# A change to a kernel

A Trainium2 kernel in raw Bass. Each change is traced through the code before it is run; then its result is given, and at the end why.

## The inputs

From the reference program:

~~~python
D_MODEL = 1024
BATCH = 1
SEQ = 256
DEPTH = 2
HEAD_DIM = 64
D_MIX = D_MODEL
POOL_WIDTH = D_MIX // 4
POOL_WINDOWS = (2, 4, 8, 16)
POOL_GROUP = POOL_WIDTH // len(POOL_WINDOWS)
MOBA_WIDTH = D_MIX // 4
MOBA_HEADS = MOBA_WIDTH // HEAD_DIM
MOBA_BLOCK = 256
MOBA_TOPK = 3
MOBA_QCHUNK = 32
DIL_WIDTH = D_MIX // 4
DIL_HEADS = DIL_WIDTH // HEAD_DIM
DILATIONS = ((128, 1), (512, 4), (2048, 16))
CONV_WIDTH = D_MIX - POOL_WIDTH - MOBA_WIDTH - DIL_WIDTH
CONV_KERNEL = 31
ROPE_THETA = 500000.0
ROPE_DIMS = HEAD_DIM // 4
D_FF = 2816
RMS_EPS = 1e-6
LN_EPS = 1e-5
NEG_INF = -1e30
OFF_POOL = 0
OFF_MOBA = OFF_POOL + POOL_WIDTH
OFF_DIL = OFF_MOBA + 3 * MOBA_WIDTH
OFF_CONV = OFF_DIL + 3 * DIL_WIDTH
D_IN = OFF_CONV + 2 * CONV_WIDTH
GRID_W = 64
CTX_LEN = 256
EPS = 1e-6
NEG_INF_2 = -1e30
MIX_WIDTH = D_MODEL
A_GROUPS = 4
A_CHUNK = 128
A_WIDTH = MIX_WIDTH // 2
A_GDIM = A_WIDTH // A_GROUPS
B_HEADS = 8
B_WIDTH = MIX_WIDTH - A_WIDTH
B_HDIM = B_WIDTH // B_HEADS
def setup_inputs(seed=0):
    out = dict(first_inputs(seed))
    for name, value in second_inputs(seed + 1).items():
        if name != "x":
            out[name + "_2"] = value
    return out
def setup_inputs(seed=0):
    import zlib
    import numpy as np
    out = dict(_drawn_inputs(seed))
    spreads = {}
    factors = {'conv_b': 6.396,
     'conv_ln_b': 8.0,
     'a_b_s_2': 3.235,
     'a_v_g_2': 5.624,
     'b_rpb_2': 6.343,
     'c_q_g_2': 8.0,
     'c_k_g_2': 8.0,
     'conv_b_2': 5.417}
    for name, (base, spread) in spreads.items():
        noise = np.random.default_rng([zlib.crc32(name.encode()), seed]).standard_normal(out[name].shape)
        drawn = base * np.exp(spread * noise) if base else spread * noise
        out[name] = __import__('jax').numpy.asarray(drawn.astype(out[name].dtype))
    for name, factor in factors.items():
        out[name] = (out[name] * factor).astype(out[name].dtype)
    return out
~~~

## The kernel

This version passes the check below. Parts that the changes do not touch are left out, as marked.

~~~python
from contextlib import ExitStack
import numpy as np
import concourse.bass as bass
from concourse import mybir
F = mybir.dt.float32
R = mybir.dt.float32r
I32 = mybir.dt.int32
ACT = mybir.ActivationFunctionType
ALU = mybir.AluOpType
AX = mybir.AxisListType.X
MUL, ADD, SUB = ALU.mult, ALU.add, ALU.subtract
DEPTH = 2
# ... lines 13 to 22 left out
    at, out = 0, {}
# ... lines 24 to 27 left out
class Signal:
    def __init__(self, sem, step):
        self.sem, self.step, self.count, self.at, self.known = sem, step, 0, {}, False
    def tick(self, key):
        self.count += self.step
        self.also(key)
        return self.sem, self.step
    def also(self, key):
        if not self.known:
            self.at[key] = self.count
# ... lines 38 to 71 left out
def program(nc, a, out):
    with ExitStack() as ctx:
# ... lines 74 to 78 left out
        X = sb("X", [128, 2, 8, 256])
        xx = sb("xx", [128, 2, 8, 512], R)
        xh, xl = xx[:, 0, :, :], xx[:, 1, :, :]
# ... lines 82 to 101 left out
        ps = [ctx.enter_context(nc.psum_tensor(f"ps{i}", [128, 512], F)) for i in range(8)]
# ... lines 103 to 115 left out
        gain_in = {key: signal("gain_in_" + "".join(map(str, key)), 16) for key in
                   ("final", ("m", 0, 0), ("m", 0, 1), ("f", 0, 0), ("f", 0, 1), ("m", 1, 0))}
        product = signal("product")
        w_high, x_high, squared, rooted = (signal(n) for n in ("w_high", "x_high", "squared", "rooted"))
# ... lines 120 to 122 left out
        w_low, x_low, summed, scaled = (signal(n) for n in ("w_low", "x_low", "summed", "scaled"))
        normed, hidden, resid, tapped = (signal(n) for n in ("normed", "hidden", "resid", "tapped"))
# ... lines 125 to 127 left out
        y_out, shifted_low = (signal(n) for n in ("y_out", "shifted_low"))
# ... lines 129 to 131 left out
        def const(name):
            i, n = ca_at[name]
            return ca[:, i:i + n]
# ... lines 135 to 140 left out
        def v(name, k=0, n=1):
            i = v_at[name][0] + k
            return vec[:, i:i + n]
        def f32(ap):
            return ap.bitcast(F)
# ... lines 146 to 149 left out
        def T(i):
            return tmp[:, i, :]
        def mcol(l, c, k, s):
            return mod[:, l, 8 * c + k, s:s + 1]
        def stream(b, s):
            return X[:, s, 2 * b:2 * b + 2, :]
        order = weight_order()
        unit = {nj: u for u, nj in enumerate(order)}
# ... lines 158 to 164 stand in the diff
            given_to.setdefault(now, []).append(u)
            last[p] = u
            if name == "w_out":
                last[3] = u
        def wide(t, u):
            if place[u] == 3:
                return (xh if t is wh else xl)[:, :, 256:512]
# ... lines 172 to 176 left out
        def mix_at(k):
            if k in (2, 3, 6, 7):
                return xh[:, k, 256:512], xl[:, k, 256:512]
            n, at = (k // 4, 256 * (k % 4))
            return hh[:, n, at:at + 256], hl[:, n, at:at + 256]
        def out_both(k, lo):
            return xh[:, k, lo:lo + 256], xl[:, k, lo:lo + 256]
        def by_token(t):
            return t.rearrange("p (t f) -> p t f", t=2)
        def half_of(t, b):
            return t[:, b % 2, 512 * (b // 2):512 * (b // 2) + 512]
        def piece(b):
            return half_of(Xt, b)
        Xs = [by_token(X[:, q, :, :].rearrange("p k n -> p (k n)")) for q in range(2)]
        Ys = [by_token(big[:, 2048 * q:2048 * q + 2048]) for q in range(2)]
        def bound(q, what):
# ... lines 193 to 198 stand in the diff
            return resid[prev, b if prev[0] != "mix" else b // 2 * 2 + 1]
        before = {("mix", 0): ("ffn1", 0), ("ffn2", 0): ("mix", 0), ("ffn1", 1): ("ffn2", 0), ("mix", 1): ("ffn1", 1),
                  ("ffn2", 1): ("mix", 1), ("final", 0, 0): ("ffn2", 1)}
        def gain(s, k):
            return v({"mix": "mix_norm"}.get(s[0], s[0] + "_norm"), 8 * s[1] + k)
        def ada_buf(f):
# ... lines 205 to 239 left out
        gain_rows = {"final": (T(4), T(5)), ("m", 0, 0): (T(4), T(5)), ("m", 0, 1): (aux[:, 0, :], aux[:, 1, :]),
# ... lines 241 to 263 left out
        class Heads:
# ... lines 265 to 275 left out
            def bank(self, h, q):
                return self.sbank[2 * q + h % 2] if self.banks2(h) else self.sbank[h % 2]
            def score(self, h, q):
                W, off = self.heads[h]["W"][q], 0 if self.banks2(h) else 256 * q
# ... lines 280 to 301 left out
        class Attention:
# ... lines 303 to 318 left out
            def bank(self, u, i):
# ... lines 320 to 403 left out
        def tensor(pe):
            freed = {}
            def claim(b):
                if b in freed:
                    pe.wait_ge(*freed[b])
            def mm(o, lhsT, rhs, start, stop):
                return pe.matmul(o, lhsT, rhs, start=start, stop=stop, skip_group_check=True)
            def mm3(o, lh, ll, rh, rl, start, stop):
                mm(o, ll, rh, start, False)
                mm(o, lh, rl, False, False)
                return mm(o, lh, rh, False, stop)
            def x_cols(k, lo, n):
                return xh[:, k, lo:lo + n], xl[:, k, lo:lo + n]
            def w_cols(u, k, lo, n):
                return wide(wh, u)[:, k, lo:lo + n], wide(wl, u)[:, k, lo:lo + n]
# ... lines 419 to 440 left out
            def halves(u, banks, key, x_waits=None, aside={}):
# ... lines 442 to 446 left out
                for n, (k, c) in enumerate(steps):
# ... lines 448 to 454 left out
                    W, L = w_cols(u, k, 128 * c, 128)
# ... lines 456 to 460 left out
            def tokens(u, banks, keys, tiles, x_waits=None, together=False, aside={}, last=True, source=None):
# ... lines 462 to 467 left out
                for n, (k, i) in enumerate(steps):
# ... lines 469 to 476 left out
                    hi, lo_ = (x[:, 128 * i:128 * i + 128] for x in source(k)) if source else x_cols(k, 128 * tiles[i], 128)
# ... lines 478 to 563 left out
            def bound_turn(B, *ps_):
                for p in ps_:
                    b = turn_bank[B][p]
                    claim(b)
                    pe.wait_ge(*normed[norm_of(B), p // 2 * 2 + 1])
                    for t in range(2):
                        for c in range(2):
                            m = pe.transpose(ps[b][:, 256 * c + 128 * t:256 * c + 128 * t + 128],
                                             Ys[B[2]][:, t, 256 * p + 128 * c:256 * p + 128 * c + 128], const("ident"))
                    m.then_inc(*product.tick((norm_of(B), "turn", p)))
                    freed[b] = x_low[norm_of(B), p]
# ... lines 575 to 819 left out
            def out_proj(l, name, streams, x_waits, aside):
                order_ = [(0, q) for q in streams] + [(j, q) for q in streams for j in (1, 2, 3)]
                for n, (j, q) in enumerate(order_):
                    B = ("m", l, q)
                    tokens(unit[name, j], [n], [(B, "y", j)], (2 * q, 2 * q + 1), x_waits[q] if j == 0 else None, False,
                           aside.get((j, q), {}), last=q == streams[-1])
                    freed[n] = y_out[B, j]
            def even():
# ... lines 828 to 831 left out
                tokens(u[2], [0], [("even", "va", 2, 1)], (2, 3), xw[1], True,
                       last=False)
# ... lines 834 to 875 left out
                waits = [[[mixed["even", "x", k]] if k < 4 else [x_low["even", "o", 4 * q + k - 4]] for k in range(8)]
                         for q in range(2)]
                out_proj(0, "w_out_ab", (0, 1), waits, {
                    (2, 1): {10: lambda: bound_turn(B[0], 0, 1), 14: lambda: bound_turn(B[0], 2, 3)}})
            def conv_ffn(l, streams, first_aside, down_aside):
# ... lines 881 to 887 left out
                for n, q in enumerate(streams):
                    for i in range(2):
# ... lines 890 to 892 left out
                        xw = [[x_low[(("m", l, q), 1), k // 2]] for k in range(8)]
                        last = n == len(streams) - 1
                        chunks(u, first_banks[i], keys if last else ctx_keys, 256, xw if i == 0 else None, True, 256 * q,
                               first_aside.get((q, i), {}), at=(256 * q, n == 0) if len(streams) > 1 else None, last=last)
                for i in range(2):
                    for c, b in enumerate(first_banks[i]):
                        freed[b] = tapped[s, i, 0, c]
                for j in range(1, 11):
                    for i in range(2):
                        bs = banks()
                        chunks(unit["w_up", 22 * l + 11 * i + j], bs, [(s, "up", i, j, c) for c in range(len(bs))], N)
# ... lines 904 to 909 stand in the diff
                u = [unit["w_qkv", j] for j in range(6)]
                xw = [[[x_low[(P[q], 1), k // 2]] for k in range(8)] for q in range(2)]
                chunks(u[0], [0], [("odd", "q", 0)], 256, xw[0], True, 0)
                freed[0] = copied["odd", "q", 0]
                chunks(u[1], [1], [("odd", "q", 1)], 256, None, True, 0)
                freed[1] = copied["odd", "q", 1]
                chunks(u[4], [6, 7], [("odd", "k main", c) for c in range(2)], 256, None, True, 0,
                       {0: lambda: bound_turn(P[1], 0, 1), 6: lambda: bound_turn(P[1], 2, 3)}, at=(0, True), last=False)
                chunks(u[4], [6, 7], [("odd", "k", c) for c in range(2)], 256, xw[1], True, 256, at=(256, False))
                freed[6], freed[7] = copied["odd", "k raw", 0], copied["odd", "k raw", 1]
                def root(x, t, b, at):
                    pe.wait_ge(*squared["odd", x])
                    if at == 0:
                        claim(b)
                    for n in range(4):
                        m = mm(ps[b][:, at + 2 * n:at + 2 * n + 2], T(t)[:, 128 * n:128 * n + 128], const("headcols"),
                               True, True)
                    m.then_inc(*product.tick(("odd", "root", x)))
                    freed[b] = rooted["odd", x]
                def scale(x, t, b):
                    claim(b)
                    pe.wait_ge(*scaled["odd", x])
# ... lines 932 to 934 left out
                    m.then_inc(*product.tick(("odd", "scale", x)))
                    freed[b] = normed["odd", x]
                def turn(x, t, b, lo, n):
                    if lo == 0:
                        claim(b)
                    pe.wait_ge(*normed["odd", x])
                    mm(ps[b][:, lo:lo + n], const("rope2"), T(t)[:, 0:n], True, True).then_inc(
# ... lines 942 to 951 left out
                def step2():
                    turn("k0", 0, 6, 0, 256)
                    turn("k1", 1, 6, 256, 256)
                    scale("q0", 2, 7)
                    scale("q1", 3, 3)
                    root("q2", 4, 2, 0)
                def step3():
                    turn("q0", 2, 6, 0, 512)
                    turn("q1", 3, 7, 0, 512)
                    scale("q2", 4, 0)
                    root("q3", 0, 1, 0)
                def step4():
                    turn("q2", 4, 6, 0, 512)
                    scale("q3", 0, 0)
                def step5():
                    turn("q3", 0, 7, 0, 512)
                chunks(u[2], [4], [("odd", "q", 2)], 256, aside={3: step0, 11: step1})
                freed[4] = copied["odd", "q", 2]
                chunks(u[3], [5], [("odd", "q", 3)], 256, aside={3: step2})
                freed[5] = copied["odd", "q", 3]
                tokens(u[5], [2, 3], [("odd", "v", 0), ("odd", "v", 1)], (0, 1, 2, 3),
                       aside={1: step3, 9: step4, 17: step5, 23: lambda: attend(H, 0), 25: lambda: attend(H, 1)})
# ... lines 974 to 980 stand in the diff
                pe.wait_ge(*modulated[0])
                pe.wait_ge(*modulated[1])
                for i, (l, c) in enumerate(((0, 16), (0, 40))):
                    pe.transpose(ps[4][0:16, 128 * i:128 * i + 128], mod[:, l, c:c + 8, :].rearrange("p k s -> p (k s)"),
                                 const("ident"))
                pe.transpose(ps[4][0:8, 256:384], mod[:, 1, 16:24, 0], const("ident"))
                pe.transpose(ps[4][0:8, 384:512], v("final_norm", 0, 8), const("ident")).then_inc(*product.tick("gain lines"))
# ... lines 988 to 993 left out
            for l in range(DEPTH):
# ... lines 995 to 998 left out
                else:
                    ffn("ffn2", l, None, {2: lambda: (stat(C, 3, 5, summed[C]), gain_lines_()), 3: lambda: spread(C, 4, 6, normed[C, 3]),
                                          7: ctx_first, 9: ctx_last})
            freed[7] = modulated[1]
            even()
            M = [("m", 0, q) for q in range(2)]
            E = ("f", 0, 0)
# ... lines 1006 to 1012 stand in the diff
                for t in range(2):
                    for c in range(2):
                        m = pe.transpose(ps[4 + p][:, 256 * c + 128 * t:256 * c + 128 * t + 128],
                                         Xs[0][:, t, 256 * p + 128 * c:256 * p + 128 * c + 128], const("ident"))
                m.then_inc(*product.tick(("out x", p)))
            for p in range(4):
                claim(p)
                pe.wait_ge(*normed["out", p // 2 * 2 + 1])
                for t in range(2):
                    for c in range(2):
                        m = pe.transpose(ps[p][:, 256 * c + 128 * t:256 * c + 128 * t + 128],
                                         Ys[0][:, t, 256 * p + 128 * c:256 * p + 128 * c + 128], const("ident"))
                m.then_inc(*product.tick(("out y", p)))
        def scalar(act):
# ... lines 1027 to 1032 left out
            def high_after(u):
                for n in given_to.get(u, ()):
                    high(n)
            def table_of(f):
                if table.count:
                    act.wait_ge(table.sem, table.count)
                act.activation(tiny[:, 0:1], v("eps6"), f).then_inc(*table.tick(0))
# ... lines 1040 to 1051 left out
            def root2(key, b, R_, eps):
                act.wait_ge(*product[key, "stat"])
                act.activation(R_, ps[b][:, 0:4].rearrange("p (t s) -> p t s", s=2)[:, :, 0], ACT.Sqrt,
                               bias=v(eps)).then_inc(*rooted.tick(key))
            def x_high_parts(s, p):
                for c in range(2):
                    act.wait_ge(*product[s, "turn", p])
                    act.activation(xh[:, 2 * p + c, 0:256], ps[p][:, 256 * c:256 * c + 256], ACT.Copy,
                                   scale=gain(s, 2 * p + c)).then_inc(*x_high.tick((s, p)))
            def squares(s, *pieces):
                for b in pieces:
                    act.wait_ge(*piece_in(before[s], b))
                    act.activation(T(b), piece(b), ACT.Square, accum_out=sq[:, b:b + 1]).then_inc(*squared.tick((s, b)))
            def root(s):
                act.wait_ge(*summed[s])
                act.activation(sd, ss, ACT.Sqrt, bias=v("eps6"), scale=1.0 / 1024).then_inc(*rooted.tick(s))
# ... lines 1068 to 1084 left out
            def enter_first(s):
                act.wait_ge(*norm_in[0])
                for i in range(2):
                    act.wait_ge(*x_in[i][0])
                    for k in range(4 * i, 4 * i + 4):
                        act.activation(xh[:, k, 0:256], X[:, 1, k, :], ACT.Copy, scale=gain(s, k)).then_inc(
# ... lines 1091 to 1097 left out
                for b in range(4):
                    act.wait_ge(*copied["tokens", b])
                    act.activation(T(b), piece(b), ACT.Square, accum_out=sq[:, b:b + 1]).then_inc(*squared.tick((s, b)))
# ... lines 1101 to 1107 left out
            def hid_high(s, n, hid, j, q, ready):
# ... lines 1109 to 1111 left out
                act.activation(pair(hh[:, n % 2, :]), hid[:, 2 * j:2 * j + 2, 256 * q:256 * q + 256],
                               ACT.Copy).then_inc(*x_high.tick((s, "h", n)))
# ... lines 1114 to 1139 left out
            def exps(H, p):
                for h, hd in H.pair_of(p):
                    for q in range(2):
                        act.wait_ge(*row_max[H.name, h, q if H.banks2(h) else 1])
                        W, e = hd["W"][q], H.e(h, q, hd["W"][q])
# ... lines 1145 to 1147 left out
                        act.activation(e, e if hd["mask"] else H.score(h, q), ACT.Exp, bias=c[:, 0:1], scale=hd["scale"],
                                       accum_out=c[:, 2:3]).then_inc(*exped.tick((H.name, h, q)))
# ... lines 1150 to 1155 left out
            def turned_out(H, p):
                for h, hd in H.pair_of(p):
                    for q in range(2):
# ... lines 1159 to 1161 left out
                        W = hd["W"][q]
# ... lines 1163 to 1169 left out
            def unit_exps(A, u):
                for i, hd in A.pair_of(u):
# ... lines 1172 to 1174 left out
                    for j, (q, off, n) in enumerate(A.parts(u)):
                        act.activation(A.e(u, i)[:, off:off + n], ps[A.bank(u, i)][:, off:off + n], ACT.Exp,
                                       bias=A.stat(u, "max", i, j), accum_out=A.stat(u, "sum", i, j)).then_inc(
# ... lines 1178 to 1199 left out
            def mixer(l):
# ... lines 1201 to 1208 left out
                def value(j, n):
                    act.wait_ge(*product[s, "in", j])
                    for t in range(2):
                        act.activation(vs[n][:, t, :], ps[at["in", j]][:, 256 * t:256 * t + 256], ACT.Copy,
                                       scale=Rc[:, t:t + 1]).then_inc(*copied.tick((s, n)))
# ... lines 1214 to 1238 left out
                for c in range(2):
                    act.wait_ge(*product[s, "pool"])
                    act.activation(mix_at(c)[0], ps[at["pool"]][:, 256 * c:256 * c + 256], ACT.Copy,
                                   scale=v("pool_scale", 2 * l + c)).then_inc(*x_high.tick((s, "x", c)))
# ... lines 1243 to 1262 left out
                for c in range(2):
                    act.wait_ge(*product[s, "back"])
                    act.activation(T(2)[:, 256 * c:256 * c + 256], ps[at["back"]][:, 256 * c:256 * c + 256], ACT.Silu,
                                   bias=v("conv_ln_b", 2 * l + c), scale=v("conv_ln_g", 2 * l + c)).then_inc(
# ... lines 1267 to 1283 left out
            def spread_norm(key, s, tiles, b, mods, parts=range(4)):
                for p in parts:
                    t = T(tiles[p])
                    for n in range(2):
                        A, B = mods(2 * p + n, s)
                        act.wait_ge(*normed[key, p])
                        act.activation(t[:, 256 * n:256 * n + 256], t[:, 256 * n:256 * n + 256], ACT.Identity,
                                       bias=B, scale=A).then_inc(*shifted.tick((key, p)))
# ... lines 1292 to 1296 left out
            def pre_ffn(l):
                return lambda k, s: (mcol(l, 4, k, s), mcol(l, 3, k, s))
# ... lines 1299 to 1329 left out
            def bound_squares(B, b, bank, earlier=None):
                q = B[2]
                if earlier:
                    act.wait_ge(*squared[earlier, "x", b])
                if b == 0 and q == 0:
                    table_of(ACT.Sqrt)
                act.wait_ge(*product[bound_product(B, b)])
                if B[0] == "m":
                    for t in range(2):
                        act.activation(T(b)[:, 256 * t:256 * t + 256], ps[bank][:, 256 * t:256 * t + 256], ACT.Square,
                                       accum_out=bound(q, "y")[:, 4 * t + b:4 * t + b + 1]).then_inc(
                                           *squared.tick((B, "y", b)))
                else:
                    k = 4 * (b % 2) + b // 2
                    act.activation(T(b), ps[bank][:, :], ACT.Square, accum_out=bound(q, "y")[:, k:k + 1]).then_inc(
                        *squared.tick((B, "y", b)))
            def stream_squares(B):
                for b in range(4):
                    act.wait_ge(*resid[(*B, b)])
                    act.wait_ge(*squared[(("final", 0, 0), b) if B[0] == "pre" else (B, "y", b)])
                    k = 2 * (b % 2) + b // 2
                    act.activation(T(b), half_of(Xs[B[2]], b), ACT.Square,
                                   accum_out=bound(B[2], "x")[:, k:k + 1]).then_inc(*squared.tick((B, "x", b)))
            def bound_root(B, n):
                q = B[2]
                act.wait_ge(*summed[B, n])
                act.activation(bound(q, ("root", n)), bound(q, ("sum", n)), ACT.Sqrt, bias=v("eps6"),
                               scale=1.0 / 1024).then_inc(*rooted.tick((B, n)))
            def bound_high(B, mods, *ps_):
                q = B[2]
                for p in ps_:
                    for c in range(2):
                        A, S = mods(2 * p + c, q)
                        act.wait_ge(*product[norm_of(B), "turn", p])
                        act.activation(xh[:, 2 * p + c, 256 * q:256 * q + 256],
                                       ps[turn_bank[B][p]][:, 256 * c:256 * c + 256], ACT.Identity, bias=S,
                                       scale=A).then_inc(*x_high.tick((norm_of(B), p)))
            def even():
# ... lines 1368 to 1395 left out
                for j, banks in ((4, (0, 1)), (5, (2, 3)), (6, (6, 7)), (7, (1, 2))):
                    for c in range(2):
                        act.wait_ge(*product["even", "u", j, c])
                        act.activation((Qe if j < 6 else Ke)[:, 2 * (j % 2) + c, :], ps[banks[c]][:, :], ACT.Copy,
                                       scale=1.0 if j < 6 else 0.125).then_inc(*copied.tick(("even", "qk", j, c)))
# ... lines 1401 to 1446 left out
            def conv_ffn(l, streams, aside, chain):
# ... lines 1448 to 1453 left out
                def middle(i, j, bs):
                    for c, b in enumerate(bs):
# ... lines 1456 to 1460 left out
                        for k, sl in subs:
                            f = 22 * i + 2 * j + k
                            act.activation(pair(T(t))[:, sl, :], pair(ps[b][:, :])[:, sl, :], ACT.Identity,
                                           bias=v("conv_b_2", 44 * l + f), scale=v("conv_w_2", 132 * l + 44 + f)).then_inc(
# ... lines 1465 to 1500 left out
            def odd():
# ... lines 1502 to 1514 left out
                def square(x, t, b, ready):
# ... lines 1516 to 1518 left out
                    act.activation(T(t), ps[b][:, :], ACT.Square).then_inc(*squared.tick(("odd", x)))
                def root(x, n, at):
                    act.wait_ge(*product["odd", "root", {"k0": "k1", "q0": "q1"}.get(x, x)])
                    act.activation(hcol[:, 16 * n:16 * n + 8], ps[{"q3": 1}.get(x, 2)][:, at:at + 8], ACT.Sqrt,
                                   bias=v("eps6")).then_inc(*rooted.tick(("odd", x)))
                def copy(x, t, b, gain, key):
                    act.wait_ge(*product["odd", "scale", x])
                    act.activation(T(t), ps[b][:, :], ACT.Copy, scale=v(gain)).then_inc(*copied.tick(key))
# ... lines 1527 to 1539 left out
                for n in range(2):
                    act.wait_ge(*normed["odd", f"k{n}"])
# ... lines 1542 to 1544 left out
                root("q2", 1, 0)
# ... lines 1546 to 1551 left out
                high_after(u[3])
                copy("q2", 4, 4, "q_g", ("odd", "q", 2))
                root("q3", 2, 0)
                copy("q3", 0, 5, "q_g", ("odd", "q", 3))
                attend(H, 0)
                attend(H, 1)
                for n in range(2):
                    act.wait_ge(*product["odd", "v", n])
                    act.activation(Vo[:, 2 * n:2 * n + 2, :], pair(ps[2 + n][:, :]), ACT.Copy).then_inc(
                        *copied.tick(("odd", "v", n)))
                gains(("m", 1, 0), y_out[("f", 0, 0), 3])
# ... lines 1563 to 1577 stand in the diff
            def sines(which):
                act.wait_ge(*angle["sin", which])
                act.activation(ropes[:, which, :], aux[:, 0, 256:512], ACT.Sin).then_inc(*copied.tick(("sin", which)))
            enter_first(("ffn1", 0))
            ffn("ffn1", 0, {4: lambda: sines(1), 7: lambda: sines(0)})
            enter(("mix", 0))
# ... lines 1584 to 1589 left out
            ffn("ffn2", 1, {}, {1: ctx_squares, 2: lambda: (ctx_root(), gain_lines_out())} | {
                p + 3: lambda p=p: ctx_spread(p) for p in range(4)} | {
                    8: lambda: (gains("final", x_low[("pre", 0, 1), 3]), ctx_tokens(0), ctx_tokens(1)),
# ... lines 1593 to 1618 left out
        def vector(dve):
            def low_part(u):
                dve.wait_ge(*w_high[u])
                dve.tensor_tensor(wide(wl, u), raw[:, u % SLOTS, :].rearrange("p (k n) -> p k n", k=8), f32(wide(wh, u)),
                                  SUB).then_inc(*w_low.tick(u))
            def low_after(u):
                for n in given_to.get(u, ()):
                    low_part(n)
            def add_squares(key, b, acc, t):
                dve.wait_ge(*squared[key, b])
                if summed.count:
                    dve.wait_ge(summed.sem, summed.count)
                dve.tensor_tensor(acc, acc, t, ADD).then_inc(*summed.tick((key, b)))
            def diagonal(key, R_, t):
                dve.wait_ge(*rooted[key])
                dve.reciprocal(R_[:, 2:4], R_[:, 0:2]).then_inc(*scaled.tick((key, "r")))
                for t_ in range(2):
                    dve.wait_ge(*scaled[key, "r"])
                    dve.tensor_scalar(t[:, 128 * t_:128 * t_ + 128], const("ident"), R_[:, 2 + t_:3 + t_], 256.0, MUL,
                                      MUL).then_inc(*scaled.tick((key, "diag")))
            def x_low_parts(s, p):
                for c in range(2):
                    dve.wait_ge(*x_high[s, p])
                    dve.scalar_tensor_tensor(out=xl[:, 2 * p + c, 0:256], in0=ps[p][:, 256 * c:256 * c + 256],
                                             scalar=gain(s, 2 * p + c), in1=f32(xh[:, 2 * p + c, 0:256]), op0=MUL,
                                             op1=SUB).then_inc(*x_low.tick((s, "x", 2 * p + c)))
            def residual(s, b):
                dve.wait_ge(*product[s, "down", b])
                dve.scalar_tensor_tensor(out=piece(b), in0=ps[b][:, :], scalar=Rh[:, b % 2:b % 2 + 1], in1=piece(b),
                                         op0=MUL, op1=ADD).then_inc(*resid.tick((s, b)))
            def sums(s):
                dve.wait_ge(*squared[s, 3])
                dve.tensor_tensor(ss, sq[:, 0:2], sq[:, 2:4], ADD).then_inc(*summed.tick(s))
            def roots(s):
                dve.wait_ge(*rooted[s])
                dve.reciprocal(Rc, sd).then_inc(*scaled.tick((s, "r")))
                dve.wait_ge(*scaled[s, "r"])
                dve.tensor_scalar(Rh, Rc, 0.5, None, MUL).then_inc(*scaled.tick((s, "half")))
                for t in range(2):
                    dve.tensor_scalar(T(4)[:, 128 * t:128 * t + 128], const("ident"), Rc[:, t:t + 1], 256.0, MUL,
                                      MUL).then_inc(*scaled.tick((s, "diag")))
# ... lines 1660 to 1673 left out
            def low_half(u, i):
                at = slice(1024 * i, 1024 * i + 1024)
                dve.wait_ge(*w_high[u if i else ("first half", u)])
                dve.tensor_tensor(wl[:, u, at], raw[:, u, at], f32(wh[:, u, at]), SUB).then_inc(
                    *w_low.tick(u if i else ("first half", u)))
            def enter_first(s):
                for i in range(2):
                    for k in range(4 * i, 4 * i + 4):
                        dve.wait_ge(*x_high[s, k])
                        dve.scalar_tensor_tensor(out=xl[:, k, 0:256], in0=X[:, 1, k, :], scalar=gain(s, k),
                                                 in1=f32(xh[:, k, 0:256]), op0=MUL, op1=SUB).then_inc(
# ... lines 1685 to 1765 left out
            def masks(H, p):
                for h, hd in H.pair_of(p):
                    for q in range(2):
                        if hd["mask"]:
                            e, S = H.e(h, q, hd["W"][q]), H.score(h, q)
# ... lines 1771 to 1807 left out
            def unit_maxima(A, u):
                for i, hd in A.pair_of(u):
                    S, parts = ps[A.bank(u, i)], A.parts(u)
# ... lines 1811 to 1831 left out
                        dve.tensor_scalar(e, e, A.stat(u, "over", i, j), None, MUL).then_inc(
                            *divided.tick((A.name, u, i)))
# ... lines 1834 to 2025 left out
            def bound_evict(B, b, bank):
                q = B[2]
                dve.wait_ge(*squared[B, "y", b])
                dve.wait_ge(*gain_in[B][0])
                if B[0] == "m":
                    rows = gain_rows[B][b // 2][:, 256 * (b % 2):256 * (b % 2) + 256]
                    i = dve.tensor_tensor(Ys[q][:, :, 256 * b:256 * b + 256], pair(ps[bank][:, :]), both(rows), MUL)
                else:
                    i = dve.tensor_tensor(half_of(Ys[q], b), ps[bank][:, :], gain_rows[B][b // 2], MUL)
                i.then_inc(*y_out.tick((B, b)))
            def bound_sum(B, n):
                q = B[2]
                m = bound(q, "yx"[n]).rearrange("p (t j) -> p t j", t=2)
                if n == 0 and B[0] == "f":
                    m = m[:, :, 0:2]
                dve.wait_ge(*squared[B, "yx"[n], 3])
                dve.tensor_reduce(bound(q, ("sum", n)), m, AX, ADD).then_inc(*summed.tick((B, n)))
# ... lines 2043 to 2047 left out
            def bound_resid(B):
                q = B[2]
                bound_over(B, 0)
                for b in range(4):
                    dve.wait_ge(*y_out[B, 3])
                    dve.scalar_tensor_tensor(out=half_of(Xs[q], b), in0=half_of(Ys[q], b),
                                             scalar=bound(q, ("over", 0))[:, b % 2:b % 2 + 1], in1=half_of(Xs[q], b),
                                             op0=MUL, op1=ADD).then_inc(*resid.tick((*B, b)))
            def bound_norm(B):
                q = B[2]
                bound_sum(B, 1)
                bound_over(B, 1)
                for b in range(4):
                    dve.wait_ge(*resid[(*B, b)])
                    dve.tensor_scalar(half_of(Ys[q], b), half_of(Xs[q], b), bound(q, ("over", 1))[:, b % 2:b % 2 + 1],
                                      None, MUL).then_inc(*normed.tick((norm_of(B), b)))
            def bound_low(B, mods, *ps_):
                q = B[2]
                for p in ps_:
                    t = T(4 + p % 2)
                    if p >= 2:
                        dve.wait_ge(*x_low[norm_of(B), p - 2])
                    for c in range(2):
                        A, S = mods(2 * p + c, q)
                        dve.wait_ge(*x_high[norm_of(B), p])
                        dve.tensor_scalar(t[:, 256 * c:256 * c + 256], ps[turn_bank[B][p]][:, 256 * c:256 * c + 256],
                                          A, S, MUL, ADD).then_inc(*shifted_low.tick((norm_of(B), p)))
                    dve.wait_ge(*shifted_low[norm_of(B), p])
                    dve.tensor_tensor(xl[:, 2 * p:2 * p + 2, 256 * q:256 * q + 256], pair(t),
                                      f32(xh[:, 2 * p:2 * p + 2, 256 * q:256 * q + 256]), SUB).then_inc(
                                          *x_low.tick((norm_of(B), p)))
            def pre_mixer(l):
                return lambda k, s: (mcol(l, 1, k, s), mcol(l, 0, k, s))
            def pre_ffn(l):
                return lambda k, s: (mcol(l, 4, k, s), mcol(l, 3, k, s))
# ... lines 2083 to 2160 left out
            def conv_ffn(l, streams, chain):
# ... lines 2162 to 2167 left out
                def sides(i, j, bs):
                    for c, b in enumerate(bs):
                        P3, T3 = pair(ps[b][:, :]), pair(T(conv_tile(ns, i, j, c)))
                        subs = [(c, slice(0, 2))] if ns == 2 else [(n, slice(n, n + 1)) for n in range(2)]
                        for k, sl in subs:
                            f = 132 * l + 22 * i + 2 * j + k
                            dve.wait_ge(*shifted[s, i, j, c, subs[-1][0]])
                            dve.scalar_tensor_tensor(out=T3[:, sl, 1:256], in0=P3[:, sl, 0:255], scalar=v("conv_w_2", f),
                                                     in1=T3[:, sl, 1:256], op0=MUL, op1=ADD).then_inc(
                                                         *tapped.tick((s, i, j, c, "left", k)))
                        for k, sl in subs:
                            f = 132 * l + 88 + 22 * i + 2 * j + k
                            dve.wait_ge(*tapped[s, i, j, c, "left", k])
                            dve.scalar_tensor_tensor(out=T3[:, sl, 0:255], in0=P3[:, sl, 1:256], scalar=v("conv_w_2", f),
                                                     in1=T3[:, sl, 0:255], op0=MUL, op1=ADD).then_inc(
# ... lines 2183 to 2216 left out
            def odd():
# ... lines 2218 to 2232 left out
                def root(x, t, n):
                    c = hcol[:, 16 * n:16 * n + 16]
                    dve.wait_ge(*rooted["odd", x])
                    dve.reciprocal(c[:, 8:16], c[:, 0:8]).then_inc(*scaled.tick(("odd", x, "r")))
                    dve.wait_ge(*scaled["odd", x, "r"])
                    dve.tensor_scalar(T(t).rearrange("p (n f) -> p n f", f=64),
                                      c[:, 8:16].unsqueeze(2).to_broadcast([128, 8, 64]), 0.125 if x[0] == "k" else 1.0,
                                      None, MUL).then_inc(*scaled.tick(("odd", x)))
                def scale(x, t, b, key):
                    dve.wait_ge(*copied[key])
                    dve.tensor_tensor(T(t), T(t), ps[b][:, :], MUL).then_inc(*normed.tick(("odd", x)))
                def turn_q(j, t, b):
                    x = ("odd", f"q{j}")
                    dve.wait_ge(*normed[x])
# ... lines 2247 to 2249 left out
                def turn_k(n):
                    x, at = f"k{n}", slice(256 * n, 256 * n + 256)
                    dve.wait_ge(*product["odd", "turn", "k1"])
                    dve.tensor_tensor(T(5)[:, at], ps[6][:, at], sin2, MUL).then_inc(*roped.tick(("odd", x, "sin")))
                    dve.tensor_tensor(Ko[:, n, 0:256], T(n)[:, 0:256], cos2, MUL).then_inc(*roped.tick(("odd", x, "cos")))
                    dve.wait_ge(*roped["odd", x, "cos"])
                    dve.tensor_tensor(Ko[:, n, 0:256], Ko[:, n, 0:256], T(5)[:, at], ADD).then_inc(
# ... lines 2257 to 2268 left out
                root("q2", 4, 1)
                low_after(u[2])
# ... lines 2271 to 2277 left out
                scale("q2", 4, 0, ("odd", "q", 2))
                root("q3", 0, 2)
                low_after(u[3])
                turn_q(2, 4, 6)
                scale("q3", 0, 0, ("odd", "q", 3))
                turn_q(3, 0, 7)
                attend(H, 0)
                attend(H, 1)
                for n in range(2, len(H.units) + 3):
# ... lines 2287 to 2300 stand in the diff
                *picked.tick(0))
            ffn("ffn1", 0, {2: lambda: (angles(), whole_turns(0.0)), 3: lambda: remainders(1), 5: lambda: whole_turns(0.25), 6: lambda: remainders(0)})
            enter(("mix", 0))
            mixer(0)
            ffn("ffn2", 0)
# ... lines 2306 to 2312 left out
            def chain0(n, ahead):
                if n == 19:
                    ahead()
                    for b in range(3):
                        bound_evict(("f", 0, 0), b, b)
                    bound_sum(("f", 0, 0), 0)
# ... lines 2319 to 2330 left out
            for b in range(4):
                if b == 3:
                    bound_sum(O, 0)
                dve.wait_ge(*squared[O, "y", b])
                dve.tensor_copy(half_of(Ys[0], b), ps[b][:, :]).then_inc(*y_out.tick((O, b)))
            bound_over(O, 0)
            for b in range(4):
                dve.wait_ge(*y_out[O, b])
                dve.tensor_scalar(half_of(Ys[0], b), half_of(Ys[0], b), bound(0, ("over", 0))[:, b % 2:b % 2 + 1], None,
                                  MUL).then_inc(*normed.tick(("out", b)))
            for k in range(8):
# ... lines 2342 to 2344 left out
                dve.scalar_tensor_tensor(out=X[:, 1, k, :], in0=ps[k // 2][:, at], scalar=mcol(1, 5, k, 0),
                                         in1=X[:, 1, k, :], op0=MUL, op1=ADD).then_inc(
                                             *resid.tick(("out", k // 2)))
        def gpsimd(pool):
# ... lines 2349 to 2353 left out
            def sum_rows(fs):
                pool.wait_ge(*gated["c"])
                load_rows(fs[0])
                for f in fs:
# ... lines 2358 to 2361 left out
                    for k in (0, 4):
                        pool.wait_ge(*multiplied[f, k + 3])
                        pool.tensor_tensor(rows[:, k:k + 2, :], rows[:, k:k + 2, :], rows[:, k + 2:k + 4, :], ADD).then_inc(
                            *folded.tick((f, k)))
                    pool.wait_ge(*folded[f, 4])
                    pool.tensor_tensor(rows[:, 0:2, :], rows[:, 0:2, :], rows[:, 4:6, :], ADD).then_inc(*folded.tick((f, 8)))
# ... lines 2368 to 2370 left out
                    pool.tensor_tensor(row_sum(f), rows[:, 0, :], rows[:, 1, :], ADD).then_inc(*rows_summed.tick(f))
# ... lines 2372 to 2374 left out
            for l in range(DEPTH):
# ... lines 2376 to 2378 left out
                pool.wait_ge(*x_low[("ffn1", l), "h", 10])
# ... lines 2380 to 2389 left out
            for h in range(8):
# ... lines 2391 to 2394 left out
                pool.tensor_tensor(t, t, both(two("near")), ADD).then_inc(*biased.tick(h))
# ... lines 2396 to 2450 left out
    return c_all.astype(np.float32), [m.astype(np.float32) for m in c_one], [m.astype(np.float32) for m in c_two]
def _layout(i):
# ... lines 2453 to 2473 left out
    const = np.broadcast_to(np.array([[1e-6, 1e-5]], np.float32), (128, 2))
# ... lines 2475 to 2482 left out
    key = np.arange(256)[None, None, :]
# ... lines 2484 to 2515 left out
~~~

## The check

Each version is built for the chip and then run in the instruction-level simulator with its race detector on. The run must end, and the outputs must be finite and agree with the reference within bounds. A version can fail by a data race, a semaphore race, a deadlock, NaN or inf, wrong values, a read of memory that it has not written, or a refusal by the build. The simulator fills memory that was never written with NaN and refuses most reads of bytes that still belong to an earlier tile.

## Change 1, to the kernel above

~~~diff
--- before.py
+++ after.py
@@ -158,7 +158,10 @@
         four = unit["ffn2_down", 11]
         place, taken_from, given_to, last, now = [], [], {}, {}, -1
         for u, (name, j) in enumerate(order):
-            p = min(range(4 if u < four and name != "w_out" else 3), key=lambda n: last.get(n, -1))
+            if u == unit["w_out_c", 3]:
+                last[3] = unit["w_qkv", 5]
+            p = min(range(4 if u < four and name != "w_out" or u >= unit["w_out_c", 3] else 3),
+                    key=lambda n: last.get(n, -1))
             place.append(p)
             taken_from.append(last.get(p))
             now = max(now, last.get(p, -1))
@@ -193,6 +196,12 @@
             a, z = {"y": (0, 8), "x": (8, 12), ("sum", 0): (12, 14), ("root", 0): (14, 16), ("over", 0): (16, 18),
                     ("sum", 1): (18, 20), ("root", 1): (20, 22), ("over", 1): (22, 24)}[what]
             return bcol[:, q, a:z]
+        def tile_bound(what, t):
+            if what in ("y", "x"):
+                return bound(0, what)[:, {"y": 4, "x": 2}[what] * t:{"y": 4, "x": 2}[what] * t + 2]
+            return bound(0, what)[:, t:t + 1]
+        def turned_tile(t, k):
+            return ps[4 + 2 * t + k // 4][:, 128 * (k % 4):128 * (k % 4) + 128]
         def norm_of(B):
             return B if B[0] == "pre" else (B, 1)
         def piece_in(prev, b):
@@ -904,6 +913,39 @@
                         for c, b in enumerate(bs):
                             freed[b] = tapped[s, i, j, c]
                 conv_down(s, l, streams, down_aside)
+            def turn_tile(t):
+                B = ("m", 1, 0)
+                for k in range(8):
+                    if k % 4 == 0:
+                        claim(4 + 2 * t + k // 4)
+                        pe.wait_ge(*normed[norm_of(B), t + 2 * (k // 4)])
+                    m = pe.transpose(turned_tile(t, k), Ys[0][:, t, 128 * k:128 * k + 128], const("ident"))
+                    if k % 4 == 3:
+                        m.then_inc(*product.tick((norm_of(B), "turn", t, k // 4)))
+                        freed[4 + 2 * t + k // 4] = x_low[norm_of(B), t, k // 2]
+            def out_tiles():
+                B = ("m", 1, 0)
+                for t in range(2):
+                    for j in range(4):
+                        u, bank = unit["w_out_c", j], 2 * t + j // 2
+                        pe.wait_ge(*w_low[u])
+                        if j % 2 == 0:
+                            claim(bank)
+                        for k in range(8):
+                            if t == 0 and j == 0:
+                                pe.wait_ge(*x_low["odd", "o", k])
+                            if (t, j, k) == (1, 2, 4):
+                                turn_tile(0)
+                            hi, lo_ = x_cols(k, 128 * t, 128)
+                            W, L = w_cols(u, k, 0, 256)
+                            m = mm3(ps[bank][:, 256 * (j % 2):256 * (j % 2) + 256], hi, lo_, W, L, k == 0, k == 7)
+                        m.then_inc(*product.tick((B, "part", t, j)))
+                        if t:
+                            product.also(("unit", u))
+                        if j % 2:
+                            product.also((B, "y", t + j - 1))
+                            freed[bank] = y_out[B, t + j - 1]
+                turn_tile(1)
             def odd():
                 H = odd_heads()
                 P = [("f", 0, q) for q in range(2)]
@@ -974,7 +1016,7 @@
                 freed[2], freed[3] = copied["odd", "v", 0], copied["odd", "v", 1]
                 for n in range(2, len(H.units) + 3):
                     attend(H, n)
-                out_proj(1, "w_out_c", (0,), [[[x_low["odd", "o", k]] for k in range(8)]], {})
+                out_tiles()
             C = ("pre", 0, 1)
             def gain_lines_():
                 claim(4)
@@ -1006,7 +1048,6 @@
             conv_ffn(0, (0, 1), {(0, 1): {11: lambda: bound_turn(M[1], 0, 1), 15: lambda: bound_turn(M[1], 2, 3)}},
                      {(21, 4): lambda: bound_turn(E, 0, 1), (21, 6): lambda: bound_turn(E, 2, 3)})
             odd()
-            bound_turn(("m", 1, 0), 0, 1, 2, 3)
             conv_ffn(1, (0,), {}, {})
             for p in range(4):
                 claim(4 + p)
@@ -1563,15 +1604,45 @@
                 for n in range(2, len(H.units) + 3):
                     attend(H, n)
                 high_after(u[5])
+                table_of(ACT.Sqrt)
                 B = ("m", 1, 0)
-                for j in range(4):
-                    bound_squares(B, j, j)
-                    if j < 3:
-                        high_after(unit["w_out_c", j])
-                bound_root(B, 0)
-                stream_squares(B)
-                bound_root(B, 1)
-                bound_high(B, pre_ffn(1), 0, 1, 2, 3)
+                def tile_squares(t, h):
+                    b = t + 2 * h
+                    act.wait_ge(*product[B, "y", b])
+                    act.activation(T(b), ps[2 * t + h][:, :], ACT.Square,
+                                   accum_out=tile_bound("y", t)[:, h:h + 1]).then_inc(*squared.tick((B, "y", b)))
+                def tile_root(t, n):
+                    act.wait_ge(*summed[B, n, t])
+                    act.activation(tile_bound(("root", n), t), tile_bound(("sum", n), t), ACT.Sqrt, bias=v("eps6"),
+                                   scale=1.0 / 1024).then_inc(*rooted.tick((B, n, t)))
+                def tile_stream(t):
+                    for h in range(2):
+                        b = t + 2 * h
+                        act.wait_ge(*resid[(*B, b)])
+                        act.wait_ge(*squared[B, "y", b])
+                        act.activation(T(b), half_of(Xs[0], b), ACT.Square,
+                                       accum_out=tile_bound("x", t)[:, h:h + 1]).then_inc(*squared.tick((B, "x", b)))
+                def tile_high(t):
+                    for k in range(8):
+                        A, S = pre_ffn(1)(k, 0)
+                        act.wait_ge(*product[norm_of(B), "turn", t, k // 4])
+                        act.activation(xh[:, k, 128 * t:128 * t + 128], turned_tile(t, k), ACT.Identity, bias=S,
+                                       scale=A).then_inc(*x_high.tick((norm_of(B), t, k // 2)))
+                tile_squares(0, 0)
+                tile_squares(0, 1)
+                tile_root(0, 0)
+                tile_stream(0)
+                tile_root(0, 1)
+                high_after(unit["w_out_c", 0])
+                tile_squares(1, 0)
+                high_after(unit["w_out_c", 1])
+                tile_high(0)
+                tile_squares(1, 1)
+                tile_root(1, 0)
+                tile_stream(1)
+                tile_root(1, 1)
+                tile_high(1)
+                high_after(unit["w_out_c", 2])
                 high_after(unit["w_out_c", 3])
             act.dma_start(vec[:, 0:18], a["vecs"][:, 0:18]).then_inc(*norm_in.tick(0))
             act.dma_start(vec[:, 18:v_n], a["vecs"][:, 18:v_n]).then_inc(*vec_in.tick(0))
@@ -2287,14 +2358,66 @@
                     attend(H, n)
                 low_after(u[5])
                 B = ("m", 1, 0)
-                for j in range(3):
-                    bound_evict(B, j, j)
-                    low_after(unit["w_out_c", j])
-                bound_sum(B, 0)
-                bound_evict(B, 3, 3)
-                bound_resid(B)
-                bound_norm(B)
-                bound_low(B, pre_ffn(1), 0, 1, 2, 3)
+                def tile_evict(t, h):
+                    b = t + 2 * h
+                    dve.wait_ge(*squared[B, "y", b])
+                    dve.wait_ge(*gain_in[B][0])
+                    dve.tensor_tensor(half_of(Ys[0], b), ps[2 * t + h][:, :], gain_rows[B][h], MUL).then_inc(
+                        *y_out.tick((B, b)))
+                def tile_sum(t, n):
+                    dve.wait_ge(*squared[B, "yx"[n], t + 2])
+                    dve.tensor_reduce(tile_bound(("sum", n), t), tile_bound("yx"[n], t), AX, ADD).then_inc(
+                        *summed.tick((B, n, t)))
+                def tile_over(t, n):
+                    dve.wait_ge(*rooted[B, n, t])
+                    dve.reciprocal(tile_bound(("over", n), t), tile_bound(("root", n), t)).then_inc(*scaled.tick((B, n, t)))
+                    dve.wait_ge(*scaled[B, n, t])
+                def tile_resid(t):
+                    tile_over(t, 0)
+                    for b in (t, t + 2):
+                        dve.wait_ge(*y_out[B, b])
+                        dve.scalar_tensor_tensor(out=half_of(Xs[0], b), in0=half_of(Ys[0], b),
+                                                 scalar=tile_bound(("over", 0), t), in1=half_of(Xs[0], b), op0=MUL,
+                                                 op1=ADD).then_inc(*resid.tick((*B, b)))
+                def tile_norm(t):
+                    tile_sum(t, 1)
+                    tile_over(t, 1)
+                    for b in (t, t + 2):
+                        dve.wait_ge(*resid[(*B, b)])
+                        dve.tensor_scalar(half_of(Ys[0], b), half_of(Xs[0], b), tile_bound(("over", 1), t), None,
+                                          MUL).then_inc(*normed.tick((norm_of(B), b)))
+                def tile_low(t):
+                    for p in range(4):
+                        n = 4 * t + p
+                        part = T(4 + p % 2)[:, 0:256].rearrange("p (c f) -> p c f", c=2)
+                        if n >= 2:
+                            dve.wait_ge(*x_low[norm_of(B), (n - 2) // 4, (n - 2) % 4])
+                        for c in range(2):
+                            A, S = pre_ffn(1)(2 * p + c, 0)
+                            dve.wait_ge(*x_high[norm_of(B), t, p])
+                            dve.tensor_scalar(part[:, c, :], turned_tile(t, 2 * p + c), A, S, MUL, ADD).then_inc(
+                                *shifted_low.tick((norm_of(B), t, p)))
+                        dve.wait_ge(*shifted_low[norm_of(B), t, p])
+                        at = slice(128 * t, 128 * t + 128)
+                        dve.tensor_tensor(xl[:, 2 * p:2 * p + 2, at], part, f32(xh[:, 2 * p:2 * p + 2, at]), SUB).then_inc(
+                            *x_low.tick((norm_of(B), t, p)))
+                        if t:
+                            x_low.also((norm_of(B), p))
+                tile_evict(0, 0)
+                tile_sum(0, 0)
+                tile_evict(0, 1)
+                tile_resid(0)
+                tile_norm(0)
+                low_after(unit["w_out_c", 0])
+                tile_evict(1, 0)
+                low_after(unit["w_out_c", 1])
+                tile_low(0)
+                tile_sum(1, 0)
+                tile_evict(1, 1)
+                tile_resid(1)
+                tile_norm(1)
+                tile_low(1)
+                low_after(unit["w_out_c", 2])
                 low_after(unit["w_out_c", 3])
             enter_first(("ffn1", 0))
             dve.tensor_reduce(pick[:, :], const("ident").rearrange("p (g j) -> p j g", g=4)[:, 0:24, :], AX, ADD).then_inc(
~~~

### Trace

1. Hunks in order.
   - Slot table: `w_out_c` 3 may take place 3, as may every later unit.
   - Helpers: `tile_bound` slices `bcol`; `turned_tile(t, k)` is bank 4+2t+k//4, 128 columns at 128*(k%4).
   - PE: `turn_tile` and `out_tiles` replace `out_proj(1, ...)` and the last `bound_turn`. Banks 0-3 hold the products, 4-7 the turned pieces.
   - ACT: `tile_squares`, `tile_root`, `tile_stream` and `tile_high` replace the `bound_*` calls.
   - DVE: `tile_evict` through `tile_low` do the same there.

2. Slots. With three places the last users before `w_out_c` 0 are `w_qkv` 2, 3, 5, if those units are consecutive, so c0, c1, c2 take those places. At c3, `last[3] = unit["w_qkv", 5]` is below c0, c1 and c2, so place 3 wins and `given_to[w_qkv 5]` holds c2 and c3. Both are made by `high_after(u[5])` and `low_after(u[5])`, which stand before the tile code. `out_tiles` waits `w_low[u]` for all four during t=0, and none of them now depends on a `w_out_c` unit being finished. The first four later units take the places of c0 to c3, matching the four `high_after` and `low_after` calls.

3. Place 3 is `xh/xl[:, :, 256:512]`. The last printed readers are `chunks(u[4], ..., 256, ...)` and `tokens(u[5], ..., (0, 1, 2, 3))`, and unit 5 is the later on PE. The body of `high` and the attention buffers are left out. The later `conv_ffn(1, (0,))` reads from column 0 for 256 columns, so no printed line collides.

4. PE by hand.
   - t=0, j=0,1: bank 0, halves 0:256 and 256:512; `also((B, "y", 0))` at j=1.
   - t=0, j=2,3: bank 1, key y 2. t=1 gives banks 2 and 3, keys y 1 and y 3.
   - Does the second half's `k == 0` start spoil the first half? It clears the bank's bits and not its data, and the first half is complete, so nothing is lost.
   - `tile_squares(t, h)` reads `ps[2 * t + h]` under key t+2h, the same map. `half_of(Ys[0], t+2h)` is token tile t, feature half h: right.

5. Cells of `bcol`: y columns 4t..4t+1, x columns 8+2t..9+2t, sums 12+t for n=0 and 18+t for n=1. `tile_sum(t, n)` reduces two columns after `squared[..., t + 2]`, the later of the two squares. The root goes to 14+t for n=0 and 20+t for n=1, and `tile_over` waits `rooted[B, n, t]` and then its own `scaled`. Same-engine reads after writes therefore have semaphores. `tile_resid` waits `y_out`; `tile_norm` waits `resid` before overwriting `Ys`.

6. Can the three queues block each other?
   - DVE goes through `tile_norm(0)` with ACT at `tile_root(0, 1)`, needing only y 0 and y 2 from PE.
   - PE reaches (1, 2, 4) and waits `normed` 0 and 2, which DVE gives before any wait on t=1.
   - `high_after(c0)` needs unit c0, ticked at t=1, j=0, before that stop; `high_after(c1)` needs j=1, also before it.
   - `tile_high(0)` then follows PE's turn; `tile_squares(1, 1)` needs j=3, which follows it on PE without an ACT wait. `turn_tile(1)` needs `normed` 1 and 3, produced after `tile_root(1, 1)`. No cycle appears.

7. Does `tile_high(0)` overwrite operands still in use? It writes `xh[:, k, 0:128]`. PE at t=1 reads `x_cols(k, 128, 128)`, and the t=0 matmuls precede the turn's increment; the Trainium skill (TensorE page) says matmuls complete in program order. `tile_high(1)` follows `turn_tile(1)`, after the last product. Safe.

8. Does `tile_low(0)` spoil the gain rows that `tile_evict(1, 1)` still needs? It writes `T(4)` and `T(5)`, columns 0:256. `gain_rows[("m", 1, 0)]` is in left-out lines. Its load waits `y_out[("f", 0, 0), 3]`; the buffer is not shown. Left open without weight.

9. Bank sharing between ACT and DVE in the turned pieces. `tile_high(0)`:
   - k=0,1 read bank 4 columns 0:128 and 128:256 and tick `x_high` under p=0.
   - k=2,3 read bank 4 columns 256:384 and 384:512 and tick under p=1.
   - k=4..7 read bank 5, p=2,3.

   DVE in `tile_low(0)`, p=0: `dve.wait_ge(*x_high[norm_of(B), t, p])`, then `tensor_scalar(part[:, c, :], turned_tile(t, 2 * p + c), ...)`, reading bank 4, columns 0:256. The wait is met after ACT's k=1. ACT goes straight on to k=2, whose only wait is the same `product[..., "turn", 0, 0]`, already met. So both engines read bank 4, on all partitions, with nothing ordering them.

10. Does an earlier wait keep DVE back past k=3? Before `tile_low(0)` DVE has `low_after(c1)`, waiting `w_high` of a unit that ACT makes before `tile_high(0)`; for n=0 there is no `x_low` wait. No.
   The removed `bound_high` and `bound_low` had one bank per p, with both halves ticking one key, so DVE entered only after ACT had left. The same care shows in `sides`, which waits `shifted[..., subs[-1][0]]`, and in `exps`, which waits `row_max` of q=1 when two scores share a bank. The PSUM page of the Trainium skill counts ACT and DVE on one bank and quadrant as a collision, reads against reads and disjoint columns included.

11. It recurs: p=2 against k=6,7 in bank 5, and tile 1 in banks 6 and 7. PE itself is kept off: its next claim of 4-7 waits `x_low[..., t, 1]` or `x_low[..., t, 3]`, after both DVE reads of that bank.

12. Later names: `conv_ffn` waits `x_low[(("m", l, q), 1), k // 2]`, supplied by `x_low.also((norm_of(B), p))` at t=1. `table_of(ACT.Sqrt)` now precedes the first root explicitly. Operand shapes in `tile_high` and `tile_low` are [128, 128] or pairs of it, legal, with at most one PSUM input for each DVE instruction.

13. Weighing: arithmetic, slots and progress hold on the printed lines. The fault is the packing of two p pieces into one bank while `x_high` is still ticked for each piece, so DVE's p=0 read meets ACT's k=2 read in bank 4. The forecast is an unordered PSUM bank conflict; the doubt is whether the detector counts two reads.

Verdict before the run: it fails with a data race (chance of passing: 24 in 100).

### Result

The version failed with a data race.

~~~text
PsumBankConflict: PSUM bank conflict (core 0): DVE READ(ps4) and the earlier Activation READ(ps4) both use PSUM bank 4, partitions 0-31, and nothing orders them: the earlier instruction is Activation instruction #1009 and engine DVE is only synchronized with Activation instructions through #1007.
Prior Instruction I-15331 : ACT Activation wait:S[s_product]>=736 out=[dt.float32r@s_xx_set+1536:[[8192, 128], [1, 128]]] in=[dt.float32@ps4_set+384:[[512, 128], [1, 128]], dt.float32@s_mod_set+150:[[192, 128], [1, 1]], dt.float32@s_mod_set+166:[[192, 128], [1, 1]], 0] func=ActivationFunctionType.Identity  update:S[s_x_high]++1
Current Instruction I-18824 : DVE TensorScalarPtr wait:S[s_x_high]>=196 out=[dt.float32@s_tmp_set+2048:[[3072, 128], [1, 128]]] in=[dt.float32@ps4_set:[[512, 128], [1, 128]], dt.float32@s_mod_set+160:[[192, 128], [1, 1]], dt.float32@s_mod_set+144:[[192, 128], [1, 1]]] op0=AluOpType.mult reverse0=False op1=AluOpType.add reverse1=False apply_transpose=False is_tensor_scalar_addr=False is_scalar_tensor_tensor=False is_tensor_tensor_scan=False negate_second_output=False  update:S[s_shifted_low]++1
~~~

## Trying a fix

Steps 9 to 11 found this fault. The ACT instruction #1009 at `ps4_set+384` is `tile_high(0)` at k=3; DVE at `ps4_set` is `tile_low(0)` at p=0, released by `s_x_high` 196, through #1007, k=1. DVE must wait for the bank's last ACT read.

~~~diff
--- before.py
+++ after.py
@@ -2395,5 +2395,5 @@
                         for c in range(2):
                             A, S = pre_ffn(1)(2 * p + c, 0)
-                            dve.wait_ge(*x_high[norm_of(B), t, p])
+                            dve.wait_ge(*x_high[norm_of(B), t, p // 2 * 2 + 1])
                             dve.tensor_scalar(part[:, c, :], turned_tile(t, 2 * p + c), A, S, MUL, ADD).then_inc(
                                 *shifted_low.tick((norm_of(B), t, p)))
~~~

For p=0 and 1 the wait now counts ACT's k=3, and for p=2 and 3 its k=7, so banks 4 to 7 are each left by ACT before DVE enters. `tile_high` waits only for PE, so the later wait adds no cycle, and the reused `T(4)` and `T(5)` keep their `x_low` waits. The risk is a second fault in left-out lines, in slot reuse or in the gain rows, that this early stop hid. Chance of passing: 82 in 100.

The patched version passed the check.

The run confirms that the one changed wait cures the fault: nothing is reported for bank 4 or for banks 5 to 7. It was not run on a chip, and no run tested the wait at each piece alone. It adds no more order than one shared bank needs; it gives up DVE's start on p=0 or p=2 while ACT still has the next pair of that bank to read.

## Why change 1 failed

The deciding rule is on the PSUM page of the Trainium skill and in the message: two engines may not be unordered on one bank and quadrant, even when both only read and the columns are disjoint. Before the change each p had a whole bank, so the key of p closed after ACT's last read there.

A chip would be harmed where the reads overlap: the page measured ScalarE-read with VectorE-read raising the error on every execute, with mostly wrong data.

The trace in hindsight. Steps 9 and 10 decided it, and both hold. Step 13 expects the k=2 read; the message names k=3 of the same unordered group, so the cause is the same. The result settles step 13's doubt: the detector counts two reads. Step 11's further places, p=2 in bank 5 and banks 6 and 7, follow from the same lines and are not named in the message; the patched version's wait covers them too. Step 8, the gain rows, and step 3, place 3, rested on left-out lines. The patched version leaves that code alone and passed, so the simulator found no fault there.

To carry over. When a change packs more pieces into one PSUM bank, check that any two engines' accesses to one bank and quadrant are ordered, disjoint columns and reads included. A key that is complete after one piece does not cover the first engine's later accesses to that bank, unless another wait orders them.
